# A change to a kernel

A Trainium2 kernel in Tile. Each change is traced through the code before it is run; then its result is given, and at the end why.

## The inputs

From the reference program:

~~~python
D_MODEL = 1024
BATCH = 1
SEQ = 256
DEPTH = 4
N_MIXERS = 3
N_GDN = (DEPTH + 2) // 3
N_SB = (DEPTH + 1) // 3
N_DSA = DEPTH // 3
D_FF = 2816
NORM_EPS = 1e-6
ROPE_THETA = 500000.0
Q_BLOCK = 128
GDN_HEADS = 8
GDN_HEAD_DIM = 128
GDN_DIM = GDN_HEADS * GDN_HEAD_DIM
GDN_CONV = 4
GDN_CHUNK = 64
GDN_IN = 4 * GDN_DIM + 2 * GDN_HEADS
SB_HEADS = 8
SB_HEAD_DIM = 128
SB_DIM = SB_HEADS * SB_HEAD_DIM
DSA_HEADS = 8
DSA_Q_RANK = 384
DSA_KV_RANK = 256
DSA_ROPE_DIM = 32
DSA_NOPE_DIM = 96
DSA_QK_DIM = DSA_ROPE_DIM + DSA_NOPE_DIM
DSA_V_DIM = 128
DSA_IDX_HEADS = 8
DSA_IDX_DIM = 64
DSA_TOPK_MAX = 256
DSA_IN = DSA_Q_RANK + DSA_KV_RANK + DSA_ROPE_DIM + DSA_IDX_DIM + DSA_IDX_HEADS
DEPTH_2 = 2
GRID_W = 64
CTX_LEN = 256
N_SUB = 3
NA_HEADS = 8
NA_HEAD_DIM = 64
NA_KH = 8
NA_KW = 16
ML_HEADS = 4
ML_HEAD_DIM = 128
ML_CHUNK = 128
ROPE_THETA_2 = 10000.0
SG_CHUNK = 128
SG_WIDTH = 2048
SG_GROUPS = 8
NA_WIDTH = NA_HEADS * NA_HEAD_DIM
ML_WIDTH = ML_HEADS * ML_HEAD_DIM
def setup_inputs(seed=0):
    out = dict(first_inputs(seed))
    for name, value in second_inputs(seed + 1).items():
        if name != "x":
            out[name + "_2"] = value
    return out
def setup_inputs(seed=0):
    import zlib
    import numpy as np
    out = dict(_drawn_inputs(seed))
    spreads = {}
    factors = {'dsa_cq_norm': 3.309,
     'dsa_ckv_norm': 8.0,
     'dsa_kidx_norm': 3.391,
     'na_rpb_2': 47.613,
     'ml_head_g_2': 8.0,
     'sg_ln_g_2': 8.0,
     'sg_ln_b_2': 40.959,
     'sg_b_s_2': 3.888}
    for name, (base, spread) in spreads.items():
        noise = np.random.default_rng([zlib.crc32(name.encode()), seed]).standard_normal(out[name].shape)
        drawn = base * np.exp(spread * noise) if base else spread * noise
        out[name] = jnp.asarray(drawn.astype(out[name].dtype))
    for name, factor in factors.items():
        out[name] = (out[name] * factor).astype(out[name].dtype)
    return out
~~~

## The kernel

This version passes the check below. Parts that the changes do not touch are left out, as marked.

~~~python
import math
from contextlib import ExitStack, contextmanager
import numpy as np
import concourse.bacc as bacc
import concourse.bass as bass
import concourse.tile as tile
from concourse import bass_utils, mybir
F32 = mybir.dt.float32
F32R = mybir.dt.float32r
AF = mybir.ActivationFunctionType
ALU = mybir.AluOpType
AX = mybir.AxisListType
PSUM = bass.MemoryType.PSUM
D = 1024
NT = 2
FF = 2816
EPS = 1e-6
NEG = -1e30
def units_of(rows, groups):
    out = []
    for cols in groups:
        width = sum(w for _, w in cols)
        nk = min(2 * (1024 // width), rows // 128)
        out.append([(k0, min(nk, rows // 128 - k0), cols)
                    for k0 in range(0, rows // 128, nk)])
    return out
def weave(main, other, every):
    n = 0
    for _ in main:
        n += 1
        if n % every == 0:
            next(other, None)
    for _ in other:
        pass
def skewed(n, *stages):
    for step in range(n + len(stages) - 1):
        for s in reversed(range(len(stages))):
            if 0 <= step - s < n:
                stages[s](step - s)
def window_bias(rpb):
    rows, width, kw = 4, 64, 16
# ... lines 42 to 50 left out
class Weights:
    def __init__(self, net, name, array, groups):
# ... lines 53 to 58 left out
        for g in self.groups:
            self.first.append(i)
            for k0, nk, cols in g:
                width = sum(w for _, w in cols)
                at = 0
                view = packed[i, :, :nk * width].reshape(128, nk, width)
                for c0, w in cols:
                    view[:, :, at:at + w] = array[k0 * 128:(k0 + nk) * 128, c0:c0 + w].reshape(
                        nk, 128, w).transpose(1, 0, 2)
                    at += w
                i += 1
        self.ap = net.input(name, packed)
class Net:
    def __init__(self, nc, inputs):
        self.nc = nc
        self.inputs = inputs
        self.arrays = {}
        self.n = 0
        self.mods = {}
        self.fresh = False
        self.background = iter(())
    def input(self, name, array):
        array = np.ascontiguousarray(array)
        self.arrays[name] = array
        return self.nc.dram_tensor(name, array.shape, mybir.dt.from_np(array.dtype),
                                   kind="ExternalInput").ap()
    def start(self, tc, ctx):
        self.tc = tc
        nc = self.nc
        pool = lambda name, bufs, **k: ctx.enter_context(tc.tile_pool(name=name, bufs=bufs, **k))
        self.cp = pool("consts", 1)
        self.rawp = pool("raw", 3)
        self.hip = pool("whi", 4)
# ... lines 92 to 94 left out
        self.p1 = pool("slot1", 15)
        self.sp = pool("small", 30)
        self.gp = pool("gates", 2)
        self.mp = pool("modacc", 2)
        self.acc = pool("acc", 4, space=PSUM)
        self.cx = pool("context", 6)
        self.cx.tile([128, D], F32, name="probe", tag="cx")
        self.ps = pool("ps", 4, space=PSUM)
        i = np.arange(128)
        part, free = i[:, None], i[None, :]
        blk = np.arange(32)
        tables = {
            "ident": part == free,
            "ones": np.ones((128, 128)),
            "le": part <= free,
            "lt": part < free,
            "gt": part > free,
            "ge": part >= free,
            "ident32": part % 32 == blk[None, :],
        }
        tables["after"] = (part < free) * NEG
        tables["before"] = (part > free) * NEG
        for b in (1, 2, 4, 8, 16):
            r, c = part % 32 // b, blk[None, :] // b
            tables[f"level{b}"] = (c % 2 == 1) & (r == c - 1)
        width = sum(v.shape[1] for v in tables.values())
        src = self.input("c_tables", np.concatenate([v.astype(np.float32) for v in tables.values()], 1))
        self.tables = self.cp.tile([128, width], F32, name="tables")
        nc.sync.dma_start(self.tables, src)
        at = 0
        for k, v in tables.items():
            setattr(self, k, self.tables[:, at:at + v.shape[1]])
            at += v.shape[1]
        self.mhalf = self.cp.tile([128, 1], F32, name="mhalf")
        nc.vector.memset(self.mhalf, -0.5)
    def t4(self, shape, name="a", dtype=F32):
        return self.p4.tile(shape, dtype, name=self.uid(name), tag="s4")
    def t2(self, shape, name="b", dtype=F32):
        return self.p2.tile(shape, dtype, name=self.uid(name), tag="s2")
    def t1(self, shape, name="c", dtype=F32):
        return self.p1.tile(shape, dtype, name=self.uid(name), tag="s1")
    def ts(self, n, name="s"):
        return self.sp.tile([128, n], F32, name=self.uid(name), tag="sm")
    def bank(self, shape=(128, 512), name="p"):
        return self.ps.tile(list(shape), F32, name=self.uid(name), tag="ps")
    def uid(self, s):
        self.n += 1
        return f"{s}_{self.n}"
    def wload(self, w, g, u0=0, u1=None):
        nc = self.nc
        out = []
        for j, (k0, nk, cols) in list(enumerate(w.groups[g]))[u0:u1]:
            width = sum(c for _, c in cols)
            n = nk * width
            raw = self.rawp.tile([128, 2048], F32, name=self.uid("raw"), tag="raw")
            nc.sync.dma_start(raw[:, :n], w.ap[w.first[g] + j][:, :n])
            step = -(-nk // 2)
            for a in range(0, nk, step):
                kn = min(step, nk - a)
                hi = self.hip.tile([128, kn, width], F32R, name=self.uid("wh"), tag="wh")
                lo = self.lop.tile([128, kn, width], F32R, name=self.uid("wl"), tag="wl")
                part = raw[:, a * width:(a + kn) * width].rearrange("p (k c) -> p k c", k=kn)
                nc.scalar.activation(hi, part, AF.Copy)
                nc.vector.tensor_sub(lo, part, hi)
                out.append((k0 + a, kn, hi, lo))
        return out
    def mm3(self, out, xh, xl, wh, wl, start, stop):
        t = self.nc.tensor
        t.matmul(out, xh, wh, start=start, stop=False)
        t.matmul(out, xh, wl, start=False, stop=False)
        t.matmul(out, xl, wh, start=False, stop=stop)
    def mmk(self, outs, xts, units, c0, c1, first=True, last=True, by_tile=False):
        if by_tile:
            for out, xt in zip(outs, xts):
                self.mmk([out], [xt], units, c0, c1, first, last)
            return
        for j, (k0, nk, hi, lo) in enumerate(units):
            for k in range(nk):
                for out, (xh, xl) in zip(outs, xts):
                    self.mm3(out, xh[:, k0 + k], xl[:, k0 + k], hi[:, k, c0:c1], lo[:, k, c0:c1],
                             first and j == 0 and k == 0,
                             last and j == len(units) - 1 and k == nk - 1)
    def rstd(self, x, n, eps=EPS):
        nc = self.nc
        ss, r = self.ts(1), self.ts(1)
        junk = self.t4([128, x.shape[-1]], "junk")
        nc.scalar.activation(junk, x, AF.Square, accum_out=ss)
        nc.vector.tensor_scalar(ss, ss, 1.0 / n, eps, op0=ALU.mult, op1=ALU.add)
        nc.gpsimd.tensor_tensor(r, ss, self.mhalf, op=ALU.pow)
        return r
    def parts(self, nk, name):
        make = self.t4 if nk > 4 else self.t2
        return make([128, nk, 128], name + "h", F32R), make([128, nk, 128], name + "l", F32R)
    def split(self, hi, lo, src):
        self.nc.scalar.activation(hi, src, AF.Copy)
        self.nc.vector.tensor_sub(lo, src, hi)
    def transposed(self, x, nk, gain=None, shift=None, name="xt", into=None):
        nc = self.nc
        hi, lo = into or self.parts(nk, name)
        for k0 in range(0, nk, 4):
            kn = min(4, nk - k0)
            pt = self.bank((128, 4, 128), "pt")
            for k in range(kn):
                nc.tensor.transpose(pt[:, k], x[:, (k0 + k) * 128:(k0 + k + 1) * 128], self.ident)
            if gain is None:
                self.split(hi[:, k0:k0 + kn], lo[:, k0:k0 + kn], pt[:, :kn])
                continue
            if shift is not None:
                full = self.t2([128, 4, 128], "xg")
            for k in range(kn):
                g = gain[:, k0 + k:k0 + k + 1]
                if shift is None:
                    nc.scalar.activation(hi[:, k0 + k], pt[:, k], AF.Copy, scale=g)
                    nc.vector.scalar_tensor_tensor(lo[:, k0 + k], pt[:, k], g, hi[:, k0 + k],
                                                   op0=ALU.mult, op1=ALU.subtract)
                else:
                    b = shift[:, k0 + k:k0 + k + 1]
                    nc.scalar.activation(hi[:, k0 + k], pt[:, k], AF.Identity, scale=g, bias=b)
                    nc.vector.tensor_scalar(full[:, k], pt[:, k], g, b, op0=ALU.mult, op1=ALU.add)
                    nc.vector.tensor_sub(lo[:, k0 + k], full[:, k], hi[:, k0 + k])
        return hi, lo
    def ffn(self, x, xts, rs, wgu, wdn, residual):
        nc = self.nc
        nch = 6
        acc = self.accs()
        hts = {}
        def chunk(c):
            if c:
                for _ in range(4):
                    next(self.background, None)
            if c < 5:
                ug, uu = self.wload(wgu, 2 * c), self.wload(wgu, 2 * c + 1)
                width, g0, u0 = 512, 0, 0
            else:
                ug = uu = self.wload(wgu, 10)
                width, g0, u0 = 256, 0, 256
            sgs = []
            pgs = [self.bank() for _ in range(NT)]
            self.mmk(pgs, xts, ug, 0, 512, by_tile=c == 0)
            for t in range(NT):
                sg = self.t2([128, width], "sg")
                nc.scalar.activation(sg, pgs[t][:, :width], AF.Silu, scale=1.0 if rs is None else rs[t])
                sgs.append(sg)
            pus = [p[:, width:] for p in pgs]
            if c < 5:
                pus = [self.bank() for _ in range(NT)]
                self.mmk(pus, xts, uu, 0, 512)
            for t in range(NT):
                pu, sg = pus[t], sgs[t]
                h = self.t2([128, width], "h")
                if rs is None:
                    nc.vector.tensor_mul(h, pu, sg)
                else:
                    nc.vector.scalar_tensor_tensor(h, pu, rs[t], sg, op0=ALU.mult, op1=ALU.mult)
                hts[c, t] = self.transposed(h, width // 128, name="ht")
        def down(c, n, units, tiles=range(NT)):
            for j, (_, kn, hi, lo) in enumerate(units):
                for k in range(kn):
                    for t in tiles:
                        hh, hl = hts[c, t]
                        kt = kn * j + k
                        s = slice(512 * n, 512 * n + 512) if c == 5 else slice(0, 512)
                        self.mm3(acc[t][n], hh[:, kt], hl[:, kt], hi[:, k, s], lo[:, k, s],
                                 c == 0 and kt == 0, c == 5 and kt == 1)
        chunk(0)
        for c in range(1, nch):
            chunk(c)
            for n in range(2 if c < 5 else 1):
                down(c - 1, n, self.wload(wdn, 2 * (c - 1) + n))
        u4, u5 = self.wload(wdn, 9), self.wload(wdn, 10)
        out = []
        for t in range(NT):
            down(5, 0, u5, [t])
            down(4, 1, u4, [t])
            down(5, 1, u5, [t])
            out.append(residual(x[t], acc[t], t))
        return out
    def accs(self):
        return [[self.acc.tile([128, 512], F32, name=self.uid("acc"), tag="acc") for _ in range(2)]
                for _ in range(NT)]
    def half(self, x, acc, t):
        xn = self.t4([128, D], "x")
        for n in range(2):
# ... lines 278 to 280 left out
        return xn
    def ffn_weights(self, name, gu, down):
        groups = []
        for c in range(5):
            groups += [[(512 * c, 512)], [(FF + 512 * c, 512)]]
        groups.append([(2560, 256), (FF + 2560, 256)])
        wgu = Weights(self, name + "_gu", gu, groups)
        wdn = DownWeights(self, name + "_dn", down)
        return wgu, wdn
    def cols(self, name, rows):
        a = np.concatenate([r.reshape(-1, 128) for r in rows], 0).T
        ap = self.input(name, a)
        t = self.cp.tile([128, a.shape[1]], F32, name=name)
        self.nc.sync.dma_start(t, ap)
        return t
    def rms_ffn(self, x, gain, wgu, wdn):
        xts = [self.transposed(x[t], 8, gain) for t in range(NT)]
        rs = [self.rstd(x[t], D) for t in range(NT)]
        return self.ffn(x, xts, rs, wgu, wdn, self.half)
    def load_x(self, name, a):
        ap = self.input(name, a)
        out = []
        for t in range(NT):
            xt = self.t4([128, D], "x")
            self.nc.sync.dma_start(xt, ap[t * 128:(t + 1) * 128])
            out.append(xt)
        return out
    def normed(self, x, gain):
        xts = [self.transposed(x[t], 8, gain) for t in range(NT)]
        rs = [self.rstd(x[t], D) for t in range(NT)]
        self.fresh = True
        return rs, xts
    def project(self, w, g, xts, use, tiles=range(NT)):
        units = self.wload(w, g)
        width = sum(c for _, c in w.groups[g][0][2])
        ps = [self.acc.tile([128, width], F32, name=self.uid("pj"), tag="acc") for _ in tiles]
        self.mmk(ps, [xts[t] for t in tiles], units, 0, width, by_tile=self.fresh)
        self.fresh = False
        for t, p in zip(tiles, ps):
            use(t, p)
    def project_out(self, w, xts, x, residual):
        acc = self.accs()
        for n in range(2):
            last = len(w.groups[n])
            for u in range(0, last, 2):
                units = [(k0 % 8, *more) for k0, *more in self.wload(w, n, u, u + 2)]
                parts = [xt[u // 2] if isinstance(xt, list) else xt for xt in xts]
                self.mmk([a[n] for a in acc], parts, units, 0, 512, u == 0, u + 2 == last,
                         by_tile=n == 1 and u + 2 == last)
        return [residual(x[t], acc[t], t) for t in range(NT)]
    def full(self, x, acc, t):
        xn = self.t4([128, D], "x")
        for n in range(2):
# ... lines 334 to 336 left out
    def halves(self, name, array):
        return Weights(self, name, array, [[(c, 512)] for c in range(0, array.shape[1], 512)])
# ... lines 339 to 345 left out
    def stick_breaking(self, x, gain, w_in, w_out):
        nc = self.nc
        rs, xts = self.normed(x, gain)
        qt, kt, v = [None] * 2, [None] * 2, [None] * NT
        for t in range(NT):
            v[t] = self.t4([128, 8, 128], "v")
        def heads(g, scale):
            dst = self.t4([128, 4, 256], "qk")
            def use(t, p):
                nat = self.t2([128, 512], "nat")
                nc.scalar.activation(nat, p, AF.Copy, scale=rs[t])
                pt = self.bank((128, 4, 128), "pt")
                for h in range(4):
                    nc.tensor.transpose(pt[:, h], nat[:, h * 128:(h + 1) * 128], self.ident)
                nc.vector.tensor_scalar(dst[:, :, t * 128:(t + 1) * 128], pt, scale, None, op0=ALU.mult)
            self.project(w_in, g, xts, use)
            return dst
# ... lines 363 to 368 left out
        def breaks(g, h):
            z = self.bank((128, 384), "z")
            nc.tensor.matmul(z[:, :256], kt[g][:, h, :128], qt[g][:, h, :], start=True, stop=True)
            nc.tensor.matmul(z[:, 256:], kt[g][:, h, 128:], qt[g][:, h, 128:], start=True, stop=True)
            la, lb, lf = self.t2([128, 384], "la"), self.t2([128, 384], "lb"), self.t2([128, 384], "lf")
            first = nc.scalar.activation(la, z, AF.Abs)
            with self.table_of_log_and_exp(first):
                nc.scalar.activation(la, la, AF.Exp, scale=-1.0)
                nc.scalar.activation(la, la, AF.Ln, bias=1.0)
            nc.vector.scalar_tensor_tensor(lb, z, 0.0, la, op0=ALU.min, op1=ALU.subtract)
            nc.vector.tensor_sub(lf, lb, z)
            nc.vector.tensor_mul(diag(lf), diag(lf), earlier)
            logs[g, h] = lb, lf
        def weights(g, h):
            lb, lf = logs[g, h]
            s = self.bank((128, 384), "sfx")
            nc.tensor.matmul(s[:, :256], self.gt, lf[:, :256], start=True, stop=False)
            nc.tensor.matmul(s[:, 128:256], self.ones, lf[:, 256:], start=False, stop=True)
            nc.tensor.matmul(s[:, 256:], self.gt, lf[:, 256:], start=True, stop=True)
            nc.vector.tensor_add(lb, s, lb)
            nc.scalar.activation(lb, lb, AF.Exp)
            nc.vector.tensor_mul(diag(lb), diag(lb), earlier)
            att[g, h] = lb
        def attend(g, h):
            o = self.bank((128, 256), "o")
            hs, lb = 4 * g + h, att[g, h]
            nc.tensor.matmul(o, v[0][:, hs, :], lb[:, :256], start=True, stop=False)
            nc.tensor.matmul(o[:, 128:], v[1][:, hs, :], lb[:, 256:], start=False, stop=True)
            for t in range(NT):
                hi, lo = ots[t]
                self.split(hi[:, hs], lo[:, hs], o[:, t * 128:(t + 1) * 128])
        def values(g):
            def use(t, p):
                nc.scalar.activation(v[t][:, 4 * g:4 * g + 4].rearrange("p a b -> p (a b)"), p,
                                     AF.Copy, scale=rs[t])
            self.project(w_in, 4 + g, xts, use)
        for g in range(2):
            qt[g] = heads(g, 128 ** -0.5)
            kt[g] = heads(2 + g, 1.0)
            skewed(4, lambda h: breaks(g, h), lambda h: weights(g, h))
        for g in range(2):
            values(g)
            for h in range(4):
                attend(g, h)
        return self.project_out(w_out, ots, x, self.full)
    def gdn(self, x, gain, j):
        nc, inp = self.nc, self.inputs
        H = 8
        w_in = Weights(self, f"gdn_in{j}", inp["gdn_w_in"][j],
# ... lines 418 to 424 left out
        rs, xts = self.normed(x, gain)
        ba = self.t1([128, NT, 16], "ba")
        def gates(t, p):
            nc.vector.tensor_scalar(ba[:, t], p, rs[t], None, op0=ALU.mult)
# ... lines 429 to 468 left out
        def conv_group(g6, table, g2=None, which=0):
            nat = [self.t2([128, 512], "nat") for _ in range(NT)]
            def use(t, p):
                nc.scalar.activation(nat[t], p, AF.Copy, scale=rs[t])
            self.project(w_in, g6, xts, use)
            ys = []
            for pr in range(2):
                pt = self.bank((128, 2, 256), "pt")
                for c in range(2):
                    for t in range(NT):
                        nc.tensor.transpose(pt[:, c, t * 128:(t + 1) * 128],
                                            nat[t][:, (2 * pr + c) * 128:(2 * pr + c + 1) * 128], self.ident)
                y = self.t2([128, 2, 256], "y")
                for c in range(2):
                    taps = conv[:, 4 * g6 + 2 * pr + c, :]
                    nc.scalar.activation(y[:, c], pt[:, c], AF.Copy, scale=taps[:, 3:4])
                    for s in range(1, 4):
                        nc.vector.scalar_tensor_tensor(y[:, c, s:], pt[:, c, :256 - s], taps[:, 3 - s:4 - s],
                                                       y[:, c, s:], op0=ALU.mult, op1=ALU.add)
                with self.tc.issue_after(table.ins):
                    if g2 is None:
                        nc.scalar.activation(y, y, AF.Silu)
                    else:
                        for t in range(NT):
                            nc.scalar.activation(kq[t][g2][:, 2 * pr:2 * pr + 2, which, :],
                                                 y[:, :, t * 128:(t + 1) * 128], AF.Silu)
                ys.append(y)
            return ys
        nrm = self.t1([128, 2, NT, H], "nrm")
        inv_nk = self.ts(16)
        def squares(g2, which):
            pn = self.bank((128, NT, 4), "pn")
            for t in range(NT):
                sq = self.t2([128, 4, 128], "sq")
                nc.scalar.activation(sq, kq[t][g2][:, :, which, :], AF.Square)
                for c in range(4):
                    nc.tensor.matmul(pn[:, t, c:c + 1], sq[:, c], self.ones[:, :1], start=True, stop=True)
            sc = 128.0 if which else 1.0
            n = nrm[:, which, :, 4 * g2:4 * g2 + 4]
            nc.vector.tensor_scalar(n, pn, sc, sc * EPS, op0=ALU.mult, op1=ALU.add)
            if not which:
                nc.vector.tensor_copy(bt(inv_nk)[:, :, 4 * g2:4 * g2 + 4], n)
            nc.gpsimd.tensor_tensor(n, n, self.mhalf[:, :, None].to_broadcast([128, NT, 4]), op=ALU.pow)
            if not which:
                i = bt(inv_nk)[:, :, 4 * g2:4 * g2 + 4]
                nc.vector.tensor_mul(i, i, n)
# ... lines 515 to 519 left out
        def products(g2):
            g4 = slice(4 * g2, 4 * g2 + 4)
            nk = nrm[:, 0, :, g4]
            nc.vector.tensor_mul(bt(bn)[:, :, g4], bt(beta)[:, :, g4], nk)
            nc.vector.tensor_mul(bt(bnn)[:, :, g4], bt(bn)[:, :, g4], nk)
            for t in range(NT):
                nc.vector.tensor_mul(lt_[t][:, g4], lt_[t][:, g4],
                                     bt(bnn)[:, t, g4, None].to_broadcast([128, 4, 128]))
                nc.vector.tensor_mul(qm[t][:, g4], qm[t][:, g4],
                                     nk[:, t, :, None].to_broadcast([128, 4, 128]))
            for pr in range(2):
                for t in range(NT):
                    kp = kq[t][g2][:, 2 * pr:2 * pr + 2]
                    pk = self.bank((128, 2, 2, 128), "pk")
                    for c in range(2):
                        nc.tensor.matmul(pk[:, c], kp[:, c, 0, :], kp[:, c], start=True, stop=True)
                    hs = slice(4 * g2 + 2 * pr, 4 * g2 + 2 * pr + 2)
                    nc.vector.tensor_mul(lt_[t][:, hs], pk[:, :, 0], lt_[t][:, hs])
                    nc.vector.tensor_mul(qm[t][:, hs], pk[:, :, 1], qm[t][:, hs])
            nc.vector.tensor_mul(ed[:, g4], ed[:, g4], nk[:, 0])
            pt = self.bank((128, 4, 128), "pt")
            for c in range(4):
                nc.tensor.transpose(pt[:, c], kq[0][g2][:, c, 0, :], self.ident)
            nc.vector.tensor_mul(kd[:, g4], pt, ed[:, g4, None].to_broadcast([128, 4, 128]))
        for g2 in range(2):
            conv_group(2 + g2, e_last, g2, 0)
            squares(g2, 0)
            conv_group(g2, e_last, g2, 1)
            squares(g2, 1)
            products(g2)
        vn = [self.t4([128, H, 128], "vn") for _ in range(NT)]
        zs = [self.t4([128, H, 128], "z") for _ in range(NT)]
        def rest():
            for g2 in range(2):
                ys = conv_group(4 + g2, e_last)
                yield
                for t in range(NT):
                    pt = self.bank((128, 4, 128), "pt")
                    for c in range(4):
                        nc.tensor.transpose(pt[:, c], ys[c // 2][:, c % 2, t * 128:(t + 1) * 128], self.ident)
                    nc.vector.tensor_mul(vn[t][:, 4 * g2:4 * g2 + 4], pt, inv_nk[
                        :, 8 * t + 4 * g2:8 * t + 4 * g2 + 4, None].to_broadcast([128, 4, 128]))
                yield
            for g2 in range(2):
                def use(t, p):
                    zt = zs[t][:, 4 * g2:4 * g2 + 4]
                    with self.tc.issue_after(e_last.ins):
                        nc.scalar.activation(flat(zt), p, AF.Silu, scale=rs[t])
                    nc.vector.tensor_mul(zt, zt, norm[:, None, :].to_broadcast([128, 4, 128]))
                self.project(w_in, 6 + g2, xts, use)
                yield
        weave(self.inverses(lt_), rest(), 2)
        wide4 = lambda a: a[:, :, None].to_broadcast([128, 4, 128])
        state = self.t4([128, H, 128], "state")
        inv = us = lt_
        os_ = vn
        key = lambda h, t, which: kq[t][h // 4][:, h % 4, which, :]
        for t in range(NT):
            for n in range(2):
                hs = slice(4 * n, 4 * n + 4)
                rhs = vn[t]
                if t:
                    ks = self.bank((128, 4, 128), "ks")
                    for h in range(4 * n, 4 * n + 4):
                        nc.tensor.matmul(ks[:, h % 4], key(h, t, 0), state[:, h], start=True, stop=True)
                    rhs = self.t2([128, 4, 128], "r")
# ... lines 586 to 627 left out
    def inverses(self, lts):
        nc = self.nc
        H = 8
# ... lines 631 to 633 left out
        def tiles(out, lhs, rhs):
            for h in range(H):
                for q in quads:
                    nc.tensor.matmul(out[q, h], lhs[q, h], rhs[q, h], start=True, stop=True)
        def flipped(u):
            t = small("t32")
            nc.vector.transpose(t.rearrange("p a b -> p (a b)"), u.rearrange("p a b -> p (a b)"))
            return t
# ... lines 642 to 711 left out
    def dsa(self, x, gain):
        nc, inp = self.nc, self.inputs
        H, TOPK = 8, 64
# ... lines 715 to 729 left out
        rs, xts = self.normed(x, gain)
        def rotate(dst, src, t, half, at):
            n = src.shape[1]
            b = lambda a: a[:, None, :].to_broadcast([128, n, half])
# ... lines 734 to 766 left out
        def queries(t, p):
            nc.scalar.activation(cq[t], p, AF.Copy, scale=rs[t])
            rq[t] = self.rstd(cq[t], 384)
            cqts[t] = self.transposed(cq[t], 3, gains[:, 0:3], name="cq")
# ... lines 771 to 814 left out
        def qi_src(qi):
            c = self.t1([128, H, 16], "qis")
            nc.vector.tensor_copy(c, qi[:, :, :16])
            return c
# ... lines 819 to 821 left out
        kt = [self.t4([128, 4, 256], "kt") for _ in range(2)]
# ... lines 823 to 845 left out
            def use(t, p):
                nc.scalar.activation(v[t][:, 4 * g:4 * g + 4].rearrange("p a b -> p (a b)"), p,
                                     AF.Copy, scale=rkv[t])
# ... lines 849 to 874 left out
        def attend(h):
            p = probs[h]
            o = self.bank((128, 256), "o")
            nc.tensor.matmul(o, v[0][:, h], p[:, 0:2].rearrange("p a b -> p (a b)"), start=True, stop=False)
            nc.tensor.matmul(o[:, 128:], v[1][:, h], p[:, 2], start=False, stop=True)
            for t in range(NT):
                hi, lo = ots[t]
                self.split(hi[:, h], lo[:, h], o[:, t * 128:(t + 1) * 128])
        def selections():
            for t in range(NT):
                yield from select(t)
        def heads():
            for make in (head_queries, head_keys, head_values):
                for g in range(2):
                    make(g)
                    yield
        weave(heads(), selections(), 1)
        skewed(H, scores, flips, attend)
        return self.project_out(w_out, ots, x, self.full)
    def first_block(self, x):
        inp = self.inputs
        self.background = self.modulation()
        for i in range(4):
            kind, j = i % 3, i // 3
            gains = self.cols(f"gains{i}", [inp["ffn1_norm"][i], inp["mix_norm"][i], inp["ffn2_norm"][i]])
            before = self.ffn_weights(f"ffn1_{i}", inp["ffn1_w_gu"][i], inp["ffn1_w_down"][i])
            x = self.rms_ffn(x, gains[:, :8], *before)
            gain = gains[:, 8:16]
            if kind == 0:
                x = self.gdn(x, gain, j)
            elif kind == 1:
                x = self.stick_breaking(x, gain, self.halves("sb_in", inp["sb_w_in"][j]),
                                        self.halves("sb_out", inp["sb_w_out"][j]))
            else:
                x = self.dsa(x, gain)
            after = self.ffn_weights(f"ffn2_{i}", inp["ffn2_w_gu"][i], inp["ffn2_w_down"][i])
            x = self.rms_ffn(x, gains[:, 16:], *after)
        return self.final(x, "final_norm")
    def cols_input(self, name, array):
        ap = self.input(name, array)
        t = self.cp.tile(list(array.shape), F32, name=name)
        self.nc.sync.dma_start(t, ap)
        return t
    def modulation(self):
        nc, inp = self.nc, self.inputs
        cond = self.cols_input("cond", np.concatenate(
            [inp["c_2"].reshape(8, 128).T, inp["c_ctx_2"].reshape(8, 128).T], 1))
        nc.scalar.activation(cond, cond, AF.Silu)
        yield
        for l in range(2):
            w = Weights(self, f"w_mod{l}", inp["w_mod_2"][l], [[(c, 512)] for c in range(0, 9216, 512)])
            b = self.cols_input(f"b_mod{l}", np.concatenate(
                [inp["b_mod_2"][l].reshape(72, 128).T, inp["norm_g_2"][l].reshape(24, 128).T], 1))
            terms = {0: 9, 1: 0 if l else 5}
            for m in terms:
                if terms[m]:
                    self.mods[l, m] = self.cp.tile([128, 72], F32, name=f"mod{l}{m}")
            sums = {}
            def finish(m, j, n):
                out = self.mods[l, m][:, 24 * j:24 * j + 8 * n]
                p = self.bank((128, 24))[:, :8 * n]
                for q in range(4):
                    nc.tensor.matmul(p[32 * q:32 * q + 32], self.ident32,
                                     sums[m].rearrange("p (c q) -> p q c", q=4)[:, q, :8 * n],
                                     start=True, stop=True)
                nc.vector.tensor_add(out, p, b[:, 24 * j:24 * j + 8 * n])
                s = out[:, 8:16]
                nc.vector.scalar_tensor_tensor(s, s, 1.0, b[:, 72 + 8 * j:80 + 8 * j],
                                               op0=ALU.add, op1=ALU.mult)
            for term in range(9):
                who = [m for m in terms if term < terms[m]]
                if term % 3 == 0:
                    for m in who:
                        sums[m] = self.mp.tile([128, 96], F32, name=self.uid("msum"), tag="ms", bufs=3)
                for n in range(2):
                    accs = [self.mp.tile([128, 512], F32, name=self.uid("ma"), tag="ma") for _ in who]
                    for u, (k0, nk, _) in enumerate(w.groups[2 * term + n]):
                        for a in range(0, nk, 2):
                            raw = self.gp.tile([128, 2, 512], F32, name=self.uid("mr"), tag="gate")
                            nc.sync.dma_start(raw, w.ap[w.first[2 * term + n] + u][
                                :, a * 512:a * 512 + 1024].rearrange("p (k c) -> p k c", k=2))
                            for m, acc in zip(who, accs):
                                for k in range(2):
                                    c = cond[:, 8 * m + k0 + a + k:8 * m + k0 + a + k + 1]
                                    if k0 + a + k == 0:
                                        nc.vector.tensor_scalar(acc, raw[:, k], c, None, op0=ALU.mult)
                                    else:
                                        nc.vector.scalar_tensor_tensor(acc, raw[:, k], c, acc,
                                                                       op0=ALU.mult, op1=ALU.add)
                            yield
                    for m, acc in zip(who, accs):
                        flip = self.mp.tile([128, 512], F32, name=self.uid("mf"), tag="mf", bufs=1)
                        nc.vector.transpose(flip, acc)
                        at = 16 * (term % 3 * 2 + n)
                        nc.vector.tensor_reduce(sums[m][:, at:at + 16],
                                                flip.rearrange("p (b j) -> p b j", j=32), axis=AX.X, op=ALU.add)
                for m in who:
                    if term % 3 == 2 or term == terms[m] - 1:
                        finish(m, term // 3, term % 3 + 1)
    def gate_rows(self, l, m, j):
        nc = self.nc
        col = self.mods[l, m][:, 24 * j + 16:24 * j + 24]
        out = self.gp.tile([128, D], F32, name=self.uid("gate"), tag="gate")
        for n in range(2):
            d = self.t2([128, 4, 128], "dg")
            nc.vector.tensor_mul(d, self.ident[:, None, :].to_broadcast([128, 4, 128]),
                                 col[:, 4 * n:4 * n + 4, None].to_broadcast([128, 4, 128]))
            p = self.bank()
            nc.tensor.matmul(p, self.ones, d.rearrange("p a b -> p (a b)"), start=True, stop=True)
            nc.scalar.activation(out[:, 512 * n:512 * n + 512], p, AF.Copy, scale=1.0 if j == 1 else 0.5)
        return out
    def modulated(self, x, l, m, j):
        xts = []
        for t in range(NT):
            r = self.rstd(x[t], D)
            xs = self.t4([128, D], "xs")
            self.nc.vector.tensor_scalar(xs, x[t], r, None, op0=ALU.mult)
            mod = self.mods[l, m][:, 24 * j:24 * j + 16]
            xts.append(self.transposed(xs, 8, mod[:, 8:], mod[:, :8]))
        return xts
    def gated(self, l, m, j):
        gate = self.gate_rows(l, m, j)
        def residual(x, acc, t):
            xn = self.t4([128, D], "x")
            for n in range(2):
                s = slice(n * 512, n * 512 + 512)
                self.nc.vector.tensor_mul(xn[:, s], acc[n], gate[:, s])
                self.nc.vector.tensor_add(xn[:, s], xn[:, s], x[:, s])
            return xn
        return residual
    def modulated_ffn(self, x, l, m, j, weights):
        xts = self.modulated(x, l, m, j)
        return self.ffn(x, xts, None, *weights, self.gated(l, m, j))
    def second_block(self, x):
        nc, inp = self.nc, self.inputs
        fw = {(l, i): self.ffn_weights(f"ffn_2_{l}{i}", inp["ffn_w_in_2"][l, i], inp["ffn_w_out_2"][l, i])
              for l in range(2) for i in range(2)}
        for _ in self.background:
            pass
        xc = self.load_x("ctx", inp["ctx_2"][0])
        xc = self.modulated_ffn(xc, 0, 1, 0, fw[0, 0])
        mw = self.even_weights()
        ctx = self.even_context(xc, mw)
        x = self.modulated_ffn(x, 0, 0, 0, fw[0, 0])
        x = self.even_mixer(x, ctx, mw)
        x = self.modulated_ffn(x, 0, 0, 2, fw[0, 1])
        x = self.modulated_ffn(x, 1, 0, 0, fw[1, 0])
        x = self.spatial_gating(x)
        x = self.modulated_ffn(x, 1, 0, 2, fw[1, 1])
        return self.final(x, "final_g_2")
    def final(self, x, name):
        nc = self.nc
        g = self.t4([128, D], "fg")
        nc.sync.dma_start(g, self.input(name + "_rows", np.broadcast_to(self.inputs[name], (128, D))))
        out = []
        for t in range(NT):
            r = self.rstd(x[t], D)
            o = self.t4([128, D], "x")
            nc.vector.scalar_tensor_tensor(o, x[t], r, g, op0=ALU.mult, op1=ALU.mult)
            out.append(o)
        return out
    def spatial_gating(self, x):
        nc, inp = self.nc, self.inputs
# ... lines 1038 to 1042 left out
        xts = self.modulated(x, 1, 0, 1)
# ... lines 1044 to 1053 left out
        def activations(g):
            def use(t, p):
                nc.scalar.activation(uv[t][g // 2][:, 512 * (g % 2):512 * (g % 2) + 512], p, AF.Gelu_apprx_tanh)
            self.project(w_in, g, xts, use)
# ... lines 1058 to 1091 left out
    def even_weights(self):
        inp = self.inputs
        w = Weights(self, "mix_in", inp["mix_w_in_2"][0],
                    [[(c, 512)] for c in range(0, 3584, 512)] + [[(3584, 16)]])
        b = self.cols_input("ml_gate_b", np.broadcast_to(inp["ml_gate_b_2"][0].reshape(16), (128, 16)))
        return w, b
# ... lines 1098 to 1101 left out
        def use(t, p):
            nc.vector.tensor_add(g[:, t], p, b)
# ... lines 1104 to 1115 left out
    def even_context(self, xc, mw):
        nc = self.nc
        w, b = mw
        xts = self.modulated(xc, 0, 1, 1)
        self.fresh = True
        li, lf = self.memory_gates(w, b, xts)
        kx = self.t4([128, 4, 256], "kx")
        vx = self.t4([128, NT, 512], "vx")
        kb = self.t4([128, NT, 4, 128], "kbx")
        vb = [self.t4([128, 4, 129], "vbx") for _ in range(NT)]
        self.project(w, 1, xts, lambda t, p: self.flipped_heads(p, kx, t, 1.0))
        self.project(w, 2, xts, lambda t, p: nc.scalar.activation(vx[:, t], p, AF.Copy))
        self.project(w, 4, xts, lambda t, p: nc.scalar.activation(
            kb[:, t].rearrange("p a b -> p (a b)"), p, AF.Copy, scale=128 ** -0.5))
        def values(t, p):
            nc.vector.memset(vb[t][:, :, 128:], 1.0)
            nc.scalar.activation(vb[t][:, :, :128], p.rearrange("p (a b) -> p a b", a=4), AF.Copy)
        self.project(w, 5, xts, values)
        pw = self.bank((128, NT, 2, 4))
        m = nc.tensor.matmul
        m(pw[:, 0, 0], self.gt, lf[:, 0, 0], start=True, stop=False)
        m(pw[:, 0, 0], self.ones, lf[:, 1, 0], start=False, stop=True)
        m(pw[:, 0, 1], self.lt, lf[:, 0, 1], start=True, stop=True)
        m(pw[:, 1, 0], self.gt, lf[:, 1, 0], start=True, stop=True)
        m(pw[:, 1, 1], self.lt, lf[:, 1, 1], start=True, stop=False)
        m(pw[:, 1, 1], self.ones, lf[:, 0, 1], start=False, stop=True)
        wt = self.t1([128, NT, 8], "wt")
        flat = lambda a: a.rearrange("p t d h -> p t (d h)")
        nc.vector.tensor_add(wt, flat(pw), flat(li))
        pm = self.bank((128, 512))
        m(pm[:8, 256:257], flat(lf)[:, 0], self.ones[:, :1], start=True, stop=False)
        m(pm[:8, 256:257], flat(lf)[:, 1], self.ones[:, :1], start=False, stop=True)
        for t in range(NT):
            nc.tensor.transpose(pm[:8, t * 128:(t + 1) * 128], wt[:, t], self.ident)
        mx = self.ts(1)
        dg = self.ts(8)
        nc.vector.tensor_reduce(mx[:8], pm[:8, :257], axis=AX.X, op=ALU.max)
        nc.vector.tensor_scalar(dg[:8], self.ident[:8, :8], mx[:8], None, op0=ALU.mult)
        pb = self.bank((128, 8))
        m(pb, self.ones[:8, :], dg[:8], start=True, stop=True)
        m0 = self.cp.tile([128, 8], F32, name="m0")
        nc.vector.tensor_copy(m0, pb)
        nc.vector.tensor_sub(wt, wt, m0[:, None, :].to_broadcast([128, NT, 8]))
        with self.table_of_log_and_exp(None):
            nc.scalar.activation(wt, wt, AF.Exp)
        mem = [self.t4([128, 4, 129], "mem") for _ in range(2)]
        for d in range(2):
            ka = self.t4([128, NT, 4, 128], "ka")
            nc.vector.tensor_mul(ka, kb, wt[:, :, 4 * d:4 * d + 4, None].to_broadcast([128, NT, 4, 128]))
            for n in range(2):
                pc = self.bank((128, 2, 129))
                for h in range(2):
                    for t in range(NT):
                        m(pc[:, h], ka[:, t, 2 * n + h], vb[t][:, 2 * n + h], start=t == 0, stop=t == 1)
                nc.scalar.activation(mem[d][:, 2 * n:2 * n + 2], pc, AF.Copy)
        return kx, vx, mem, m0
    def flipped_heads(self, p, dst, t, scale):
        nc = self.nc
        nat = self.t2([128, 512], "nat")
        nc.scalar.activation(nat, p, AF.Copy, scale=scale)
        self.flip4(nat, dst, t)
    def flip4(self, nat, dst, t):
# ... lines 1178 to 1180 left out
        self.nc.vector.tensor_copy(dst[:, :, t * 128:(t + 1) * 128], pt)
    def even_mixer(self, x, ctx, mw):
        nc, inp = self.nc, self.inputs
        (w, b), (kx, vx, mem, m0) = mw, ctx
# ... lines 1185 to 1194 left out
        xts = self.modulated(x, 0, 0, 1)
        so = self.t4([128, NT, 512], "so")
        def out_gate(t, p):
            nc.scalar.activation(so[:, t], p, AF.Sigmoid)
            nc.vector.tensor_mul(so[:, t], so[:, t], head_g)
# ... lines 1200 to 1405 left out
def launch(inputs, program, out_shapes):
    nc = bacc.Bacc("TRN2", target_bir_lowering=False, num_devices=1)
    net = Net(nc, inputs)
    outs = [nc.dram_tensor(f"out_{i}", s, F32, kind="ExternalOutput").ap()
            for i, s in enumerate(out_shapes)]
    with tile.TileContext(nc) as tc, ExitStack() as ctx:
        net.start(tc, ctx)
        program(net, *outs)
    r = bass_utils.run_bass_kernel_spmd(nc, [net.arrays], core_ids=[0])
    return [r.results[0][f"out_{i}"] for i in range(len(out_shapes))]
def kernel(**inputs):
    inputs = {name: np.asarray(a) for name, a in inputs.items()}
    def program(net, out):
# ... lines 1419 to 1424 left out
~~~

## The check

Each version is built for the chip and then run in the instruction-level simulator with its race detector on. The run must end, and the outputs must be finite and agree with the reference within bounds. A version can fail by a data race, a semaphore race, a deadlock, NaN or inf, wrong values, a read of memory that it has not written, or a refusal by the build. The simulator fills memory that was never written with NaN and refuses most reads of bytes that still belong to an earlier tile. Tile gives a tile its slot at its first write; tiles of one tag take their slots in the order in which the code first writes them, while other ready work may be reordered; a deadlock over slots is found when the kernel is built.

## Change 1, to the kernel above

~~~diff
--- before.py
+++ after.py
@@ -15,6 +15,7 @@
 NT = 2
 FF = 2816
 EPS = 1e-6
+FILL = (1, 0, 1, 2, 4)
 NEG = -1e30
 def units_of(rows, groups):
     out = []
@@ -76,7 +77,7 @@
         self.n = 0
         self.mods = {}
         self.fresh = False
-        self.background = iter(())
+        self.background = self.filler = iter(())
     def input(self, name, array):
         array = np.ascontiguousarray(array)
         self.arrays[name] = array
@@ -98,7 +99,6 @@
         self.mp = pool("modacc", 2)
         self.acc = pool("acc", 4, space=PSUM)
         self.cx = pool("context", 6)
-        self.cx.tile([128, D], F32, name="probe", tag="cx")
         self.ps = pool("ps", 4, space=PSUM)
         i = np.arange(128)
         part, free = i[:, None], i[None, :]
@@ -219,9 +219,9 @@
         acc = self.accs()
         hts = {}
         def chunk(c):
-            if c:
-                for _ in range(4):
-                    next(self.background, None)
+            for n in range(5 if c else 0):
+                if next(self.background, True) and c == 5:
+                    break
             if c < 5:
                 ug, uu = self.wload(wgu, 2 * c), self.wload(wgu, 2 * c + 1)
                 width, g0, u0 = 512, 0, 0
@@ -405,6 +405,7 @@
         for g in range(2):
             qt[g] = heads(g, 128 ** -0.5)
             kt[g] = heads(2 + g, 1.0)
+            self.fill(FILL[3])
             skewed(4, lambda h: breaks(g, h), lambda h: weights(g, h))
         for g in range(2):
             values(g)
@@ -546,6 +547,7 @@
             squares(g2, 0)
             conv_group(g2, e_last, g2, 1)
             squares(g2, 1)
+            self.fill(FILL[0])
             products(g2)
         vn = [self.t4([128, H, 128], "vn") for _ in range(NT)]
         zs = [self.t4([128, H, 128], "z") for _ in range(NT)]
@@ -569,6 +571,7 @@
                 self.project(w_in, 6 + g2, xts, use)
                 yield
         weave(self.inverses(lt_), rest(), 2)
+        self.fill(FILL[1])
         wide4 = lambda a: a[:, :, None].to_broadcast([128, 4, 128])
         state = self.t4([128, H, 128], "state")
         inv = us = lt_
@@ -576,6 +579,7 @@
         key = lambda h, t, which: kq[t][h // 4][:, h % 4, which, :]
         for t in range(NT):
             for n in range(2):
+                self.fill(FILL[2])
                 hs = slice(4 * n, 4 * n + 4)
                 rhs = vn[t]
                 if t:
@@ -889,11 +893,12 @@
                     make(g)
                     yield
         weave(heads(), selections(), 1)
+        self.fill(FILL[4])
         skewed(H, scores, flips, attend)
         return self.project_out(w_out, ots, x, self.full)
     def first_block(self, x):
         inp = self.inputs
-        self.background = self.modulation()
+        self.prepare()
         for i in range(4):
             kind, j = i % 3, i // 3
             gains = self.cols(f"gains{i}", [inp["ffn1_norm"][i], inp["mix_norm"][i], inp["ffn2_norm"][i]])
@@ -917,10 +922,10 @@
         return t
     def modulation(self):
         nc, inp = self.nc, self.inputs
+        yield True
         cond = self.cols_input("cond", np.concatenate(
             [inp["c_2"].reshape(8, 128).T, inp["c_ctx_2"].reshape(8, 128).T], 1))
         nc.scalar.activation(cond, cond, AF.Silu)
-        yield
         for l in range(2):
             w = Weights(self, f"w_mod{l}", inp["w_mod_2"][l], [[(c, 512)] for c in range(0, 9216, 512)])
             b = self.cols_input(f"b_mod{l}", np.concatenate(
@@ -961,16 +966,19 @@
                                     else:
                                         nc.vector.scalar_tensor_tensor(acc, raw[:, k], c, acc,
                                                                        op0=ALU.mult, op1=ALU.add)
-                            yield
+                            if k0 + a < 6:
+                                yield False
                     for m, acc in zip(who, accs):
                         flip = self.mp.tile([128, 512], F32, name=self.uid("mf"), tag="mf", bufs=1)
                         nc.vector.transpose(flip, acc)
                         at = 16 * (term % 3 * 2 + n)
                         nc.vector.tensor_reduce(sums[m][:, at:at + 16],
                                                 flip.rearrange("p (b j) -> p b j", j=32), axis=AX.X, op=ALU.add)
-                for m in who:
-                    if term % 3 == 2 or term == terms[m] - 1:
-                        finish(m, term // 3, term % 3 + 1)
+                    if n:
+                        for m in who:
+                            if term % 3 == 2 or term == terms[m] - 1:
+                                finish(m, term // 3, term % 3 + 1)
+                    yield True
     def gate_rows(self, l, m, j):
         nc = self.nc
         col = self.mods[l, m][:, 24 * j + 16:24 * j + 24]
@@ -983,14 +991,76 @@
             nc.tensor.matmul(p, self.ones, d.rearrange("p a b -> p (a b)"), start=True, stop=True)
             nc.scalar.activation(out[:, 512 * n:512 * n + 512], p, AF.Copy, scale=1.0 if j == 1 else 0.5)
         return out
-    def modulated(self, x, l, m, j):
+    def fill(self, n=1):
+        for _ in range(n):
+            next(self.filler, None)
+    def context_ffn(self, wgu, wdn):
+        nc = self.nc
+        src = self.input("ctx", self.inputs["ctx_2"][0])
+        def load(t):
+            x = self.t4([128, D], "cx")
+            nc.sync.dma_start(x, src[t * 128:(t + 1) * 128])
+            return x
+        part = lambda shape, dtype: self.cx.tile(shape, dtype, name=self.uid("cx"), tag="cx")
+        xts = [(part([128, 8, 128], F32R), part([128, 8, 128], F32R)) for _ in range(NT)]
+        self.modulated([load(t) for t in range(NT)], 0, 1, 0, xts)
+        out = [part([128, D], F32) for _ in range(NT)]
+        yield
+        def product(g):
+            ps = [self.acc.tile([128, 512], F32, name=self.uid("cp"), tag="acc") for _ in range(NT)]
+            self.mmk(ps, xts, self.wload(wgu, g), 0, 512)
+            return ps
+        for c in range(6):
+            width = 512 if c < 5 else 256
+            sgs = [self.mp.tile([128, width], F32, name=self.uid("cs"), tag="ma") for _ in range(NT)]
+            ps = product(2 * c)
+            for t in range(NT):
+                nc.scalar.activation(sgs[t], ps[t][:, :width], AF.Silu)
+            ps = [p[:, width:] for p in ps]
+            if c < 5:
+                yield
+                ps = product(2 * c + 1)
+            hts = []
+            for t in range(NT):
+                nc.vector.tensor_mul(sgs[t], ps[t], sgs[t])
+                ht = self.gp.tile([128, 2, width // 128, 128], F32R, name=self.uid("ch"), tag="gate")
+                hts.append(self.transposed(sgs[t], width // 128, into=(ht[:, 0], ht[:, 1])))
+            yield
+            units = None
+            for n in range(2):
+                if units is None or c < 5:
+                    units = self.wload(wdn, 2 * c + n)
+                ps = [self.acc.tile([128, 512], F32, name=self.uid("cd"), tag="acc") for _ in range(NT)]
+                s = slice(512 * n, 512 * n + 512)
+                for j, (_, kn, hi, lo) in enumerate(units):
+                    for k in range(kn):
+                        for t in range(NT):
+                            hh, hl = hts[t]
+                            kt = kn * j + k
+                            w = s if c == 5 else slice(0, 512)
+                            self.mm3(ps[t], hh[:, kt], hl[:, kt], hi[:, k, w], lo[:, k, w],
+                                     kt == 0, kt == width // 128 - 1)
+                for t in range(NT):
+                    if c == 0:
+                        nc.scalar.activation(out[t][:, s], ps[t], AF.Copy)
+                    else:
+                        nc.vector.tensor_add(out[t][:, s], ps[t], out[t][:, s])
+                if c < 5:
+                    yield
+        gate = self.gate_rows(0, 1, 0)
+        for t in range(NT):
+            x = load(t)
+            nc.vector.tensor_mul(out[t], out[t], gate)
+            nc.vector.tensor_add(out[t], out[t], x)
+        self.context = out
+    def modulated(self, x, l, m, j, into=(None, None)):
         xts = []
         for t in range(NT):
             r = self.rstd(x[t], D)
             xs = self.t4([128, D], "xs")
             self.nc.vector.tensor_scalar(xs, x[t], r, None, op0=ALU.mult)
             mod = self.mods[l, m][:, 24 * j:24 * j + 16]
-            xts.append(self.transposed(xs, 8, mod[:, 8:], mod[:, :8]))
+            xts.append(self.transposed(xs, 8, mod[:, 8:], mod[:, :8], into=into[t]))
         return xts
     def gated(self, l, m, j):
         gate = self.gate_rows(l, m, j)
@@ -1005,14 +1075,19 @@
     def modulated_ffn(self, x, l, m, j, weights):
         xts = self.modulated(x, l, m, j)
         return self.ffn(x, xts, None, *weights, self.gated(l, m, j))
+    def prepare(self):
+        inp = self.inputs
+        self.fw = {(l, i): self.ffn_weights(f"ffn_2_{l}{i}", inp["ffn_w_in_2"][l, i], inp["ffn_w_out_2"][l, i])
+                   for l in range(2) for i in range(2)}
+        self.background = self.modulation()
+        self.filler = self.context_ffn(*self.fw[0, 0])
     def second_block(self, x):
         nc, inp = self.nc, self.inputs
-        fw = {(l, i): self.ffn_weights(f"ffn_2_{l}{i}", inp["ffn_w_in_2"][l, i], inp["ffn_w_out_2"][l, i])
-              for l in range(2) for i in range(2)}
-        for _ in self.background:
-            pass
-        xc = self.load_x("ctx", inp["ctx_2"][0])
-        xc = self.modulated_ffn(xc, 0, 1, 0, fw[0, 0])
+        fw = self.fw
+        for rest in (self.background, self.filler):
+            for _ in rest:
+                pass
+        xc = self.context
         mw = self.even_weights()
         ctx = self.even_context(xc, mw)
         x = self.modulated_ffn(x, 0, 0, 0, fw[0, 0])
~~~

### Trace

1. The hunks in order.
- `FILL = (1, 0, 1, 2, 4)`: how many filler steps run at each place.
- `self.background = self.filler = iter(())`: a second generator slot.
- The `probe` tile of tag `cx` goes; its pool has 6 slots.
- `chunk`: four `next` calls per chunk become up to five, with a break in chunk 5 on a true value.
- `stick_breaking`, `gdn` (three places) and `dsa` gain `self.fill(...)`.
- `first_block` calls `self.prepare()`, which sets `fw`, `background` and `filler`.
- `modulation`: an initial `yield True`, `yield False` after the raw pieces with `k0 + a < 6`, `finish` moved under `if n:`, and `yield True` after each half.
- `context_ffn`: uses tags `cx`, `ma`, `gate`, `acc`, `raw`, `s4`, and reads `self.mods[0, 1]`.
- `modulated` gains `into`; `second_block` drains both generators and takes `self.context`.

2. The removed probe. The printed code neither writes nor reads it. `context_ffn` now takes four `xts` parts and two `out` parts from tag `cx`, six tiles in six slots. [128, 8, 128] and [128, 1024] in 4-byte elements are both 4096 bytes per partition. `load` uses `self.t4`, hence tag `s4`, and takes no `cx` slot. This count closes.

3. Operands of the new code. `ht` is [128, 2, width//128, 128]; at width 512 that is 1024 elements, the size of the other `gate` tiles. `transposed` with `into=(ht[:, 0], ht[:, 1])` writes them by ACT and DVE from a PSUM bank. `tensor_mul(sgs[t], ps[t], sgs[t])` has one PSUM input, which the Trainium skill permits on the Vector engine (at most one tensor input from PSUM). Legal.

4. Is `into[t]` right for the old callers? The default is `(None, None)`, so `into[t]` is None and `hi, lo = into or self.parts(nk, name)` falls to `parts`. Closed by that line.

5. The new name that matters is the read of `self.mods[0, 1]` by the filler. Its first step runs
`self.modulated([load(t) for t in range(NT)], 0, 1, 0, xts)`,
and `modulated` takes `mod = self.mods[l, m][:, 24 * j:24 * j + 16]`, that is, columns 0..15 of the tile `mod01`. They are read as `scale=g, bias=b` by the ACT `Identity` activation and as `g, b` by `tensor_scalar`. Question: who writes those columns, and by which step of the background?

6. The writer is `finish(m, j, n)`: `out = self.mods[l, m][:, 24 * j:24 * j + 8 * n]`, then `nc.vector.tensor_add(out, p, ...)`. For m = 1 the tile is only allocated earlier, by `self.cp.tile([128, 72], ...)`. With `terms = {0: 9, 1: 5}` at l = 0, the call is made under `if n:` when `term % 3 == 2 or term == terms[m] - 1`. For m = 1 the first such term is 2, with n = 1, giving `finish(1, 0, 3)` over columns 0..23. Nothing printed writes columns 0..15 earlier.

7. Steps per half. `w_mod0` has 1024 rows and groups of width 512, so `units_of` gives nk = min(2 * (1024 // 512), 8) = 4 and units at k0 = 0 and 4. The loop `for a in range(0, nk, 2)` gives k0 + a = 0, 2, 4, 6. The first three yield False; 6 does not yield; the reduction follows, then `yield True`. So each (term, n) costs four `next` calls. The constructor of `Weights` is partly left out, but `raw` of 2048 columns in `wload` and the constant 6 both agree with units of four.

8. The calls made by the first feed-forward. Block 0 runs `rms_ffn` before `gdn`. Chunk 0 makes `range(0)` calls. Chunks 1 to 4 make five each, since the break needs `c == 5`: twenty calls.
- Call 1: the initial `yield True`, before `cond` is loaded.
- Calls 2–5: term 0, n 0. Calls 6–9: term 0, n 1.
- Calls 10–13: term 1, n 0. Calls 14–17: term 1, n 1.
- Calls 18–20: term 2, n 0, three False.

9. Chunk 5. Call 21 resumes after the piece k0 + a = 4, does piece 6, flips, reduces, skips `finish` because n is 0, and yields True. Then `if next(self.background, True) and c == 5: break` is met with True and c = 5, so the loop ends on its first trip. Calls 22 to 25 would have been term 2, n 1, with `finish` inside call 25; they are not made. Five full chunks of five would be 25 = 1 + 6 * 4, exactly enough, but the break cuts at 21.

10. The first reader. `gdn` of block 0 follows immediately. In its loop over g2, after `squares(0, 1)`, `self.fill(FILL[0])` with FILL[0] = 1 calls `next(self.filler)`. `self.filler` was set in `prepare` to the real `context_ffn`, so its whole first part, `modulated` included, is emitted here. Could `gdn` advance the background before it? Lines 429 to 468 of `gdn` are left out; the printed lines advance `self.background` only in `chunk` and in the drain of `second_block`. The `weave` with `rest()` comes later and does not touch it.

11. Could a KeyError come instead? The tile is put in `self.mods[0, 1]` at call 2, so the name exists; only its bytes are missing. Could Tile order the later write before the read? It tracks accesses in the order in which the code makes them: `finish(1, 0, 3)` is emitted in the `ffn2` of block 0, after this read. The later write is therefore a write after read, and no edge makes the activation wait for it. The tile does not even have its slot at the read, since the slot comes with the first write. Nothing closes this.

12. Remaining places. After six fills in the first `gdn` (two, then four from FILL[2]), the filler stands at the yield in c = 1 with both `sgs` in the two `ma` slots. The background's next `accs` take the same tag and wait until the `sgs` transposes of the filler's next step have read them. Those transposes need a `ps` bank and not a `gate` slot, so `ma` can be freed even if two `raw` tiles hold both `gate` slots. No certain cycle follows.

13. Order of `out`: c = 0 writes both halves by `AF.Copy` before any add. At the end `gate_rows(0, 1, 0)` reads columns 16..23, by then written, since the remaining filler steps come long after `ffn2` of block 0. This closes.

14. Weighing. The read in steps 5 to 11 is certain on every schedule: 21 calls are made where 25 are needed, and the filler reads `mod01` columns 0..15 before any instruction writes them. NaN further on, or a refusal of the slotless tile at build time, would be consequences of the same read. The forecast is a failure by a read of memory never written.

Verdict before the run: it reads memory that it has not written, or goes out of bounds (chance of passing: 4 in 100).

### Result

The version deadlocked.

~~~text
DeadlockException: Deadlock detected!
Tile mr_784_4518 (needed by I-4519, InstDMACopy from kernel.py::959) is waiting for a slot of tag 'gate' of pool 'gates' (bufs=2); all of that tag's slots are held by mr_782_4506, mr_783_4512.
Tile ma_780_4504 (needed by I-4508, InstTensorScalarPtr from kernel.py::965) is waiting for a slot of tag 'ma' of pool 'modacc' (bufs=2); all of that tag's slots are held by cs_671_3970, cs_672_3971.
Tile wh_806_4582 (needed by I-4584, InstActivation from kernel.py::157) is waiting for a slot of tag 'wh' of pool 'whi' (bufs=4); all of that tag's slots are held by wh_796_4562, wh_798_4566, wh_801_4572, wh_803_4576.
Tile raw_834_4760 (needed by I-4761, InstDMACopy from kernel.py::150) is waiting for a slot of tag 'raw' of pool 'raw' (bufs=3); all of that tag's slots are held by raw_805_4580, raw_810_4590, raw_829_4726.
If the tiles on a line above must be live at the same time, raise bufs= for their tag or give some of them another tag.
  line 1498, in kernel: return launch(inputs, program, [(1, NT * 128, D)])[0]
  line 1486, in launch: with tile.TileContext(nc) as tc, ExitStack() as ctx:
~~~

## Trying a fix

The six filler steps of the first `gdn` end at the yield between `product(2)` and `product(3)`, where both `ma` slots are held by `cs_671` and `cs_672`. Their last readers lie in the next step, in `stick_breaking`. In between, `ffn2` emits `ma_780`, which waits for them; `mr_782` and `mr_783` fill `gate`. Its calls 22 to 25 also emit `finish`, whose `ps` tile waits for those sums and holds back every later `ps` tile, so the feed-forward stops and `wh` and `raw` fill. Step 12 missed this. The `FILL` line sets it off. A pause that meets the background is here to leave neither `cs` nor `ht` live: five steps, then nine and thirteen. New counts need no memory. Steps 5 to 9 also hold: the initial `yield True` leaves `mod01` unwritten for the filler.

~~~diff
--- before.py
+++ after.py
@@ -16,5 +16,5 @@
 FF = 2816
 EPS = 1e-6
-FILL = (1, 0, 1, 2, 4)
+FILL = (0, 1, 1, 2, 4)
 NEG = -1e30
 def units_of(rows, groups):
@@ -923,5 +923,4 @@
     def modulation(self):
         nc, inp = self.nc, self.inputs
-        yield True
         cond = self.cols_input("cond", np.concatenate(
             [inp["c_2"].reshape(8, 128).T, inp["c_ctx_2"].reshape(8, 128).T], 1))
~~~

The filler pauses after 5, 9 and 13 steps, each after a second down half, with `ma` and `gate` free. Each feed-forward then makes 24 calls, six whole halves, so `finish(1, 0, 3)` precedes the filler and all 36 halves end within six feed-forwards; the pause at 18 meets no background. The risk is the filler's first step, now after `weave`: its `s4` tiles meet those of `gdn` there, a total that rests on left-out lines. Projection tiles `xts` are dead by then, which likely leaves room. Chance of passing: 80 in 100.

The patched version passed the check.

The run confirms that the build completes and the outputs pass; the version was not run on a chip. The patch cures the fault and gives up `FILL[0]`'s overlap: 18 filler steps precede the final drain instead of 20. Neither hunk was tested alone. "Each feed-forward then makes 24 calls" holds for the first six; later ones make 21 on an exhausted generator. The room in `s4` was a guess at left-out lines. A separate tag for `sgs` would be another place; it was not tried and needs more memory in SBUF.

## Why change 1 failed

The slot rule of `Tile` decides this: tiles of one tag are first written in code order, so a step that waits holds back the later tiles of its tag, whoever uses them. A slot kept across a `yield` must not need, for its release, work queued behind such a waiter. Before the change only `modulation` used `ma` and `gate` in the printed lines of the first block, and the context's feed-forward ran after it was drained.

On a chip. The build stops while the instructions are being ordered, so no program exists and nothing reaches a chip.

The trace in hindsight. Step 12 went wrong. It found the state exactly, `sgs` in both `ma` slots and the background waiting, then closed it with "Those transposes need a `ps` bank and not a `gate` slot". It did not check what precedes those transposes: `self.mmk(ps, xts, self.wload(wgu, g), 0, 512)`, which needs `raw` and `wh` slots behind every `wload` of the intervening `ffn`. Nor did it ask whether that `ffn` could finish with the bank of `finish` ahead of `pgs` in tag `ps`. Printed calls and tag order show both. The `ps` bank that the quoted sentence names is itself queued behind the bank of `finish`, which waits for the sums, and these wait for the `ma` slots that the transposes would free.

Step 14 therefore ranked wrongly: a deadlock at build precedes any read in a run.

The count in steps 7 to 9 holds. The unwritten read of `mods[0, 1]` is thus a second fault, which no run reached. The patched version lacks it: without the initial `yield True`, the first feed-forward's 24 calls include `finish(1, 0, 3)`.

To carry over. When generators interleave two streams that share tags, list the tiles live at each yield and check that the step releasing them needs no slot queued behind work that itself waits, directly or through another tag, for those tiles. Follow that step from its first `wload`, not only its last reader.
